# A change to a kernel

A Trainium2 kernel in raw Bass. Each change is traced through the code before it is run; then its result is given, and at the end why.

## The inputs

From the reference program:

~~~python
D_MODEL = 1024
BATCH = 1
SEQ = 128
DEPTH = 2
DEC_BATCH = 1
DEC_SEQ = 1024
PAST_LEN = 128
GRID_W = 64
HEAD_DIM = 64
D_POOL = D_MODEL // 4
D_ATTN = D_MODEL // 2
D_DELTA = D_MODEL // 4
D_MIX = D_POOL + D_ATTN + D_DELTA
POOL_WINDOWS = (2, 4, 8, 16)
N_POOL_GROUPS = 4
POOL_GROUP_DIM = D_POOL // N_POOL_GROUPS
N_Q_HEADS = D_ATTN // HEAD_DIM
N_KV_HEADS = 2
Q_PER_KV = N_Q_HEADS // N_KV_HEADS
D_KV = N_KV_HEADS * HEAD_DIM
N_DELTA_HEADS = D_DELTA // HEAD_DIM
CONV_K = 4
CHUNK = 64
Q_BLOCK = 128
ROPE_THETA = 10000.0
EPS = 1e-6
IN_WIDTHS = (D_POOL, D_POOL, D_ATTN, D_KV, D_KV, D_ATTN, 3 * D_DELTA, 2 * N_DELTA_HEADS, 2 * N_DELTA_HEADS, D_DELTA)
D_IN = sum(IN_WIDTHS)
kernel_name = "hybrid_pool_gqa_deltanet_diffusion_step"
~~~

The reference program's inputs, by name, type and shape:

~~~text
x_prompt: float32 [1, 128, 1024]
x_sample: float32 [1, 1024, 1024]
cache_attn_k: float32 [1, 2, 128, 2, 64]
cache_attn_v: float32 [1, 2, 128, 2, 64]
state_delta: float32 [1, 2, 2, 4, 64, 64]
c: float32 [1, 1024]
c_ctx: float32 [1024]
w_mod: float32 [2, 1024, 3072]
b_mod: float32 [2, 3072]
norm_pre: float32 [2, 1024]
norm_post: float32 [2, 1024]
w_in: float32 [2, 1024, 2832]
w_out: float32 [2, 1024, 1024]
pool_w: float32 [2, 4, 64, 64]
pool_scale: float32 [2, 256]
q_norm: float32 [2, 64]
k_norm: float32 [2, 64]
conv_w: float32 [2, 4, 768]
a_log: float32 [2, 2, 4]
dt_bias: float32 [2, 2, 4]
o_norm: float32 [2, 64]
~~~

## The kernel

This version passes the check below. Parts that the changes do not touch are left out, as marked.

~~~python
from contextlib import ExitStack
import math
import concourse.bass as bass
from concourse import mybir
F32 = mybir.dt.float32
F32R = mybir.dt.float32r
ALU = mybir.AluOpType
ACT = mybir.ActivationFunctionType
AX_X = mybir.AxisListType.X
AX_XY = mybir.AxisListType.XY
P = 128
DEPTH = 2
D = 1024
KD = D // P
N_LAT, N_CTX = 1024, 128
T = N_LAT + N_CTX
NT = T // P
CTX = NT - 1
GRP = 384
# ... lines 20 to 28 left out
CHUNKS = [(O_DELTA, WC, "delta"), (O_DELTA + WC, WC, "delta"), (O_DELTA + 2 * WC, WC, "delta"),
# ... lines 30 to 38 left out
N_MASK = 6
LEVELS = 6
CHUNK = 64
# ... lines 42 to 47 left out
class Sems:
    def __init__(self, nc, ctx, stage):
        self.nc, self.ctx, self.stage, self.all = nc, ctx, stage, []
    def __call__(self, name):
        s = self.ctx.enter_context(self.nc.semaphore(f"{self.stage}_{name}"))
        self.all.append(s)
        return s
def clear(nc, sems):
    with nc.Block() as block:
        @block.sync
        def _(sp):
            numbers = sorted(s.num for s in sems.all)
            first = numbers[0]
            for n, after in zip(numbers, numbers[1:] + [None]):
                if after != n + 1:
                    sp.sem_clear(range(first, n + 1))
                    first = after
# ... lines 65 to 70 left out
        last = nc.tensor.matmul(out, a_lo(i), b_hi(i), start=False, stop=(i == n - 1))
    return last
def load_x(nc, io, eng, l, t, dst, done):
    src = io["x_prompt"][0] if t == CTX else io["x_sample"][0, t * P:t * P + P, :]
# ... lines 75 to 82 stand in the diff
COLUMN_TURNS = {9: 4, 15: 6, 20: 8, 25: 10}
BORDER = 2368
W0_HOLE = 1536
def enter_memory(nc, m, l):
    with ExitStack() as ctx:
        def sb(name, shape, dt=F32):
            return ctx.enter_context(nc.sbuf_tensor(f"in_{name}_{l}", shape, dt))
        def both(name, shape):
            with nc.sbuf_tensor(f"in_{name}_{l}", shape, F32) as raw:
# ... lines 92 to 95 left out
            v["h_hi"] = sb("h_hi", [P, KD, T], F32R)
# ... lines 97 to 118 left out
            v["h_hi"] = sb("h_hi", [P, KD, T], F32R)
# ... lines 120 to 127 left out
def enter(nc, io, m, l, ctx, v, before=None):
    sem = Sems(nc, ctx, f"in{l}")
# ... lines 130 to 141 left out
    if l == 0:
        x = zf[:, 0:X_RING * D].rearrange("p (i d) -> p i d", d=D)
        xn = zf[:, X_RING * D:(X_RING + 2) * D].rearrange("p (i d) -> p i d", d=D)
        csil = zf[:, (X_RING + 2) * D:(X_RING + 2) * D + 32 * KD].rearrange("p (k c) -> p k c", c=32)
        cond = zf[:, (X_RING + 2) * D + 32 * KD:(X_RING + 2) * D + 34 * KD].rearrange("p (k c) -> p k c", c=2)
        wm = [zzf[:, 4 * D * i:4 * D * i + 4 * D].rearrange("p (k c) -> p k c", c=512) for i in range(2)]
        wg = zf[:, 0:4 * D].rearrange("p (k c) -> p k c", c=512)
        scratch = v["scratch"]
        sq = scratch[:, 0:D]
        mrow = [scratch[:, D + 512 * n:D + 512 * n + 512] for n in range(4)]
        mrow += 2 * [zf[:, X_RING * D + 512 * n:X_RING * D + 512 * n + 512] for n in range(4)]
        ss, rsq, mod = v["ss"], v["rsq"], v["mod"]
# ... lines 154 to 160 stand in the diff
    summed, root, scaled, x_turned, x_copied = (sem(n) for n in ("summed", "root", "scaled", "x_turned", "x_copied"))
    modulated, h_high, h_done, columns_read = (sem(n) for n in ("modulated", "h_high", "h_done", "columns_read"))
    w_in = [sem(f"w_in{i}") for i in range(2)]
    w1_high = sem("w1_high")
    g_out = [sem(f"g_out{i}") for i in range(3)]
    padded, lo_done, product, emptied = sem("padded"), sem("lo_done"), sem("product"), sem("emptied")
# ... lines 167 to 172 left out
    ps, h_hi, z, zc, zu = m["ps"], v["h_hi"], m["z"], m["zc"], m["zu"]
    w_dram = layer(io["w_in"], l).rearrange("(k p) n -> p k n", p=P)
    w_mod = [layer(io["w_mod"], i).rearrange("(k p) n -> p k n", p=P) for i in range(DEPTH)]
# ... lines 176 to 185 left out
    def h_low(k, tk):
        return in_h("h_lo", k, tk)
    def ring(n):
        return (n + 4 * l) % NB
    def w_parts(i):
        if l and i == 0:
            return v["first_w"], m["first_hi"], v["first_w_lo"]
        return wst[:, i % 2], w_hi[:, i % 2], w_lo[:, i % 2]
# ... lines 194 to 201 left out
    def units(kind, cols, first=False):
# ... lines 203 to 207 left out
    def products_before(i):
        return sum(len(units(kind, cols)) for _, cols, kind in CHUNKS[:i])
    first_of = {kind: products_before([k for _, _, k in CHUNKS].index(kind)) for kind in ("pool", "tokens")}
# ... lines 211 to 214 left out
    def loads_of(i):
        c0, cols, _ = CHUNKS[i]
        return [(0, c0, WC), (WC, O_BA, NBA)] if cols > WC else [(0, c0, cols)]
# ... lines 218 to 223 stand in the diff
        if l == 0:
            act.wait_ge(x_in[t % X_RING], 16 * (t // X_RING + 1))
            act.drain()
# ... lines 227 to 233 left out
    def x_root(pool, t):
        pool.wait_ge(summed, t + 1)
        nc.gpsimd.tensor_scalar(rsq[:, t:t + 1], ss[:, t:t + 1], 1.0 / D, EPS, ALU.mult, ALU.add)
        pool.drain()
        nc.gpsimd.tensor_tensor(rsq[:, t:t + 1], rsq[:, t:t + 1], m["mhalf"][:, 0:1], ALU.pow).then_inc(root, 1)
# ... lines 239 to 253 left out
    def x_copy(act, t):
        act.wait_ge(x_turned, t + 1)
        tk = slice(P * t, P * t + P)
        nc.scalar.activation(h_raw(slice(0, KD), tk), x_banks(t), ACT.Copy).then_inc(x_copied, 1)
    def modulate(dve, g, k):
        if l:
            dve.wait_ge(x_copied, 3 * g + 3)
        for tk, c in h_parts(g):
            last = nc.vector.tensor_scalar(h_raw(k, tk), h_raw(k, tk), m["scale"][:, l, k, c:c + 1],
                                           m["shift"][:, l, k, c:c + 1], ALU.mult, ALU.add)
        last.then_inc(modulated, 1)
# ... lines 265 to 272 left out
    def first_split(dve):
        raw, hi, lo = w_parts(0)
        dve.wait_ge(w_in[0], 16)
        nc.vector.tensor_copy(hi[:], raw[:])
        dve.drain()
        nc.vector.tensor_tensor(lo[:], raw[:], hi[:].bitcast(F32), ALU.subtract).then_inc(lo_done, 1)
    def sync(sp):
        def weights(i):
            if i >= 2 + l:
                sp.wait_ge(product, products_before(i - 1))
            elif l:
                before["all_multiplied"](sp)
            for at, c0, cols in loads_of(i):
                sp.dma_start(wst[:, i % 2, :, at:at + cols], w_dram[:, :, c0:c0 + cols]).then_inc(w_in[i % 2], 16)
        def gate_weights(n):
            part, half = divmod(n % 6, 2) if n >= 6 else (2, n - 4)
            if n >= 5:
                sp.wait_ge(mod_mm, n)
            c0 = D * part + 512 * half
            sp.dma_start(wg, w_mod[n // 6][:, :, c0:c0 + 512]).then_inc(wg_in, 16)
        stored = 0
        def gates(i):
            nonlocal stored
            c0, cols, kind = CHUNKS[i]
            for j, (b, g) in enumerate(units(kind, cols)):
                sp.wait_ge(emptied, products_before(i) + j + 1)
                sp.dma_start(io["gates"][GATE_BLOCK[c0] + b, :, GRP * g:GRP * g + GRP],
                             gate[:, stored % 3, :]).then_inc(g_out[stored % 3], 16)
# ... lines 301 to 307 stand in the diff
                    if i >= X_RING:
# ... lines 309 to 319 stand in the diff
            weights(2)
            gate_weights(6)
            gate_weights(7)
# ... lines 323 to 352 left out
        for i in range(3):
            sp.wait_ge(g_out[i], 16 * (stored // 3))
        sp.wait_ge(rows_out, 32)
# ... lines 356 to 364 stand in the diff
            pool.wait_ge(mod_mm, 4)
        else:
            before["all_added"](pool)
# ... lines 368 to 373 left out
        def windows(b):
# ... lines 375 to 377 left out
            pool.drain()
            half = top if b == 0 else slice(0, P)
            nc.gpsimd.tensor_tensor(wb[half, 0:UW - 3], wa[half, 0:UW - 3], wa[half, 2:UW - 1], ALU.add)
            pool.drain()
            if b == 1:
                nc.gpsimd.tensor_tensor(wa[:, 0:UW - 7], wb[:, 0:UW - 7], wb[:, 4:UW - 3], ALU.add)
                pool.drain()
                nc.gpsimd.tensor_tensor(wb[top, 0:UW - 15], wa[top, 0:UW - 15], wa[top, 8:UW - 7], ALU.add)
                pool.drain()
# ... lines 387 to 397 left out
            pool.drain()
            for s, i, u in parts():
                nc.gpsimd.tensor_tensor(u, s, u, ALU.subtract)
            pool.drain()
# ... lines 402 to 410 left out
        pool.drain()
        nc.gpsimd.tensor_tensor(ssd[:], ssd[:], m["mhalf"][:, 0:72].rearrange("p (t h) -> p t h", h=8), ALU.pow)
        pool.drain()
        nc.gpsimd.tensor_scalar(ssd[:, :, 0:4], ssd[:, :, 0:4], HD ** -0.5, None, ALU.mult)
        pool.drain()
# ... lines 416 to 428 left out
        pool.drain()
        nc.gpsimd.tensor_tensor(ssa[:], ssa[:], m["mhalf"][:, 0:90].rearrange("p (t h) -> p t h", h=10),
                                ALU.pow).then_inc(root_a, 1)
    def vector(dve, last_half=None):
        def split(i):
            raw, hi, lo = (w[:, :, 0:CHUNKS[i][1]] for w in w_parts(i))
            if l and i == 1:
                dve.wait_ge(w1_high, 1)
            else:
                dve.wait_ge(w_in[i % 2], landed(i))
                nc.vector.tensor_copy(hi, raw)
                dve.drain()
            nc.vector.tensor_tensor(lo, raw, hi.bitcast(F32), ALU.subtract).then_inc(lo_done, 1)
        def convolve(b):
# ... lines 443 to 446 left out
            for j in range(1, 4):
                dve.drain()
# ... lines 449 to 452 left out
        def decays():
# ... lines 454 to 458 left out
            dve.drain()
            nc.vector.tensor_scalar(na, sx, -1.0, None, ALU.mult)
            dve.drain()
# ... lines 462 to 464 left out
            dve.drain()
# ... lines 466 to 472 left out
            dve.drain()
            nc.vector.scalar_tensor_tensor(out=rest, in0=sp_[:, 0], scalar=-1.0, in1=m["gc"][:],
                                           op0=ALU.mult, op1=ALU.subtract)
            dve.drain()
# ... lines 477 to 481 left out
            dve.drain()
# ... lines 483 to 487 left out
        def rotary(t):
# ... lines 489 to 496 left out
            dve.drain()
# ... lines 498 to 503 left out
            for h0, h1, i in parts:
                nc.vector.tensor_tensor(q[:, h0:h1], ra[:, h0:h1],
                                        tab[:, i].unsqueeze(1).broadcast_to([P, h1 - h0, HD]), ALU.mult)
                for e in range(2):
                    nc.vector.tensor_tensor(
                        rb[:, h0:h1].rearrange("p h (d two) -> p h d two", two=2)[:, :, :, e],
                        ra[:, h0:h1].rearrange("p h (d two) -> p h d two", two=2)[:, :, :, 1 - e],
                        tab[:, 2 + i].rearrange("p (d two) -> p d two", two=2)[:, :, e].unsqueeze(1)
                        .broadcast_to([P, h1 - h0, HD // 2]), ALU.mult)
# ... lines 513 to 526 stand in the diff
            part, i = (2, 0) if n == 4 else (n // 2 - 3, 1)
            dve.wait_ge(mod_turned, n + 2)
            bias = m["b_mod"][i][:, KD * part:KD * part + KD].unsqueeze(2).broadcast_to([P, KD, 2])
            src = ps[:, 7, 0:2 * KD].rearrange("p (j c) -> p j c", c=2)
            dst = m["shift"][:, i] if part == 0 else mod[:]
            nc.vector.tensor_tensor(dst, src, bias, ALU.add).then_inc(columns_read, 1)
            if part == 0:
                return
            dve.drain()
            w = m["npre" if part == 1 else "npost"][i].unsqueeze(2).broadcast_to([P, KD, 2])
            if part == 1:
                nc.vector.scalar_tensor_tensor(out=m["scale"][:, i], in0=mod[:], scalar=1.0, in1=w, op0=ALU.add, op1=ALU.mult)
            else:
# ... lines 540 to 563 stand in the diff
                if k in (2, 3):
                    last_half(k - 2)
# ... lines 566 to 578 stand in the diff
        split(1)
        beside((4, False))
        dve.wait_ge(padded, 1)
        split(2)
# ... lines 583 to 598 left out
        for t in range(NT):
            dve.wait_ge(sq_d, t + 1)
            nc.vector.tensor_reduce(ssd[:, t, :], sqd.rearrange("p b (h d) -> p b h d", d=HD), AX_X,
                                    ALU.add).then_inc(ss_d, 1)
# ... lines 603 to 608 left out
        for t in range(NT):
            dve.wait_ge(sq_a, t + 1)
            nc.vector.tensor_reduce(ssa[:, t, :], sqa[t % 2], AX_X, ALU.add).then_inc(ss_a, 1)
# ... lines 612 to 615 left out
        for t in range(4):
            rotary(t)
        split(10)
        for t in range(4, NT):
# ... lines 620 to 640 stand in the diff
                                        m["masks"][:, M_SEL, 0:2], start=True, stop=True)
            last.then_inc(mod_turned, 1)
        def extra(n):
            if l == 0 and n in GATE_PRODUCTS:
                mod_product(GATE_PRODUCTS[n])
            if l == 0 and n in COLUMN_TURNS:
                first = COLUMN_TURNS[n]
                pe.wait_ge(mod_copied, first + 2)
                mod_turn(first, 7)
                mod_turn(first + 1, 7)
            if l == 0 and n in NEXT_PRODUCTS:
                mod_product(NEXT_PRODUCTS[n])
            if n == decay0:
                pe.wait_ge(tok_copied, NT)
                pe.wait_ge(decay_dve, 1)
                g = m["g"]
                for d in range(2):
                    nc.tensor.matmul(ps[:, 7, 36 * d:36 * d + 36].rearrange("p (t h) -> p t h", h=4),
                                     m["masks"][:, M_INCL + d, :], g[:, :, 4 * d:4 * d + 4], start=True, stop=True)
                for c in range(2):
                    last = nc.tensor.matmul(ps[:, 7, 72 + 72 * c:144 + 72 * c].rearrange("p (t h) -> p t h", h=8),
                                            m["masks"][:, M_HALF + c, :], g[:], start=True, stop=True)
                last.then_inc(decay_mm, 1)
            elif n == decay0 + 2:
                pe.wait_ge(decay_dve, 2)
                nc.tensor.transpose(ps[0:NT * 8, 6, 0:P], gc_mix[:].rearrange("p t x -> p (t x)"),
                                    m["ident"]).then_inc(rows_mm, 1)
            elif turn0 <= n < turn0 + NT:
                t = n - turn0
                if t == 0:
                    pe.wait_ge(silu_done, 6)
                    if l == 0:
                        pe.wait_ge(columns_read, 4)
                else:
                    pe.wait_ge(tok_copied, t)
                for b in range(6):
# ... lines 677 to 682 stand in the diff
                if name[0] == "x":
                    x_turn(pe, i)
                elif name[0] == "w":
                    mod_product(i)
                else:
                    mod_turn(i, 5)
        def side_by_side(g):
            _, hi, lo = w_parts(0)
            tk = slice(GRP * g, GRP * g + GRP)
# ... lines 692 to 697 left out
            for k in range(KD):
                pe.wait_ge(h_done, KD * g + k + 1)
                for a in range(2):
                    out, ch = ps[:, ring(2 * g + a), 0:GRP], slice(P * a, P * a + P)
                    nc.tensor.matmul(out, hi[:, k, ch], h_hi[:, k, tk], start=(k == 0), stop=False)
                    nc.tensor.matmul(out, hi[:, k, ch], h_low(k, tk), start=False, stop=False)
                    last = nc.tensor.matmul(out, lo[:, k, ch], h_hi[:, k, tk], start=False, stop=(k == KD - 1))
                    if k == KD - 1:
# ... lines 706 to 715 stand in the diff
                n = 2 * (T // GRP)
                continue
            for a, g in units(kind, cols, i == 0):
                if n >= NB:
                    pe.wait_ge(emptied, n - NB + 1)
                if kind == "tokens":
                    rows = slice(P * a, P * a + P)
                    last = split3(nc, ps[:, ring(n), 0:cols],
                                  lambda k: h_hi[:, k, rows], lambda k: h_low(k, rows),
                                  lambda k: hi[:, k, 0:cols], lambda k: lo[:, k, 0:cols], KD)
                else:
                    mc = min(P, cols)
# ... lines 728 to 735 stand in the diff
    def scalar(act):
        def extra(n):
            if n in silu_after:
                b = silu_after[n]
                act.wait_ge(conv_done, b + 1)
                nc.scalar.activation(zc[:, b, 0:CV], zc[:, b, 0:CV], ACT.Silu).then_inc(silu_done, 1)
            if n == decay0 - 3:
                act.wait_ge(ba_dve, 1)
                act.wait_ge(rows_in, 16)
                nc.scalar.activation(na, na, ACT.Exp)
                nc.scalar.activation(m["ea"][:], m["alog"], ACT.Exp)
                act.drain()
                nc.scalar.activation(sp_, na, ACT.Ln, bias=1.0).then_inc(ba_act, 1)
            elif n == decay0 + 1:
                act.wait_ge(decay_dve, 2)
                act.wait_ge(decay_mm, 1)
                for d in range(2):
                    nc.scalar.activation(m["eg"][:, :, 4 * d:4 * d + 4],
                                         ps[:, 7, 36 * d:36 * d + 36].rearrange("p (t h) -> p t h", h=4), ACT.Exp)
                nc.scalar.activation(m["ekd"][:], rest, ACT.Exp)
                for c in range(2):
                    for half in range(2):
                        src = ps[64 * half:64 * half + 64, 7, 72 + 72 * c:144 + 72 * c]
                        last = nc.scalar.activation(
                            m["egl"][64 * half:64 * half + 64, c].rearrange("p t d h -> p (t d h)"),
                            src.rearrange("p (x two) -> p x two", two=2)[:, :, half], ACT.Exp)
                last.then_inc(decay_act, 1)
            elif n == decay0 + 2:
                act.wait_ge(rows_mm, 1)
                nc.scalar.activation(gc_rows[:], ps[0:NT * 8, 6, 0:P], ACT.Copy).then_inc(rows_done, 1)
            elif turn0 <= n < turn0 + NT:
                t = n - turn0
                act.wait_ge(turned, t + 1)
                nc.scalar.activation(conv_tile(t, slice(0, 4)), ps[:, 6, :].rearrange("p (b c) -> p b c", c=P), ACT.Copy)
                nc.scalar.activation(conv_tile(t, slice(4, 6)), ps[:, 7, 0:256].rearrange("p (b c) -> p b c", c=P),
# ... lines 771 to 777 stand in the diff
            act.wait_ge(cleared, 2)
            for g in range(4):
                h = 64 * (g % 2)
# ... lines 781 to 783 left out
            nc.scalar.activation(csil[:, :, 0:2], cond, ACT.Silu).then_inc(csil_done, 1)
            x_square(act, 0)
            x_square(act, 1)
            for t in range(NT):
# ... lines 788 to 796 stand in the diff
                high_part(0, k)
            x_square(act, NT - 1)
            for k in range(5, KD):
                high_part(0, k)
            x_copy(act, NT - 2)
            for k in range(6):
                high_part(1, k)
# ... lines 804 to 806 left out
            raw, hi, _ = w_parts(1)
            act.wait_ge(w_in[1], landed(1))
            nc.scalar.activation(hi[:, :, 0:WC], raw[:, :, 0:WC], ACT.Copy).then_inc(w1_high, 1)
# ... lines 810 to 813 left out
        for i, (c0, cols, kind) in enumerate(CHUNKS):
            for a, g in units(kind, cols, i == 0):
                act.wait_ge(product, n + 1)
# ... lines 817 to 853 left out
POOL_BANKS = (0, 1, 2, 3, 6, 7)
def turn_tile(j):
    return CTX if j == 0 else j - 1
def scan_chunk(s, d):
    j, c2 = s // 2, s % 2
# ... lines 859 to 867 left out
def mix_and_project(nc, io, m, l, more):
    with ExitStack() as ctx:
        sem = Sems(nc, ctx, f"delta{l}")
        def sb(name, shape):
            return place_in.enter_context(nc.sbuf_tensor(f"delta_{name}_{l}", shape, F32))
# ... lines 873 to 875 left out
        m["of"] = of_memory.enter_context(nc.sbuf_tensor(f"of_{l}", [P, NT, 256], F32))
# ... lines 877 to 882 left out
        D = both("D", [P, 2, 2, CHUNK])
# ... lines 884 to 893 left out
        ps, local, of = m["ps"], m["local"], m["of"]
# ... lines 895 to 922 left out
        def heads(bank, off=0):
# ... lines 924 to 932 left out
        with nc.Block() as block:
            @block.sync
            def _(sp):
                def row_terms(j):
                    if j >= 3:
                        sp.wait_ge(gb_add, 2 * (j - 2))
                    for c in range(2):
                        sp.dma_start(GB[rows(c), j % 3], io["gc_rows"][c, turn_tile(j)].rearrange("x i -> (x i)")
                                     .partition_broadcast(CHUNK)).then_inc(gb_in[j % 3], 16)
                row_terms(0)
                row_terms(1)
                for d in range(2):
                    sp.dma_start(S[d][:, 2], layer(io["state_delta"], l)[4 * HD * d:4 * HD * d + 4 * HD, :]
                                 .rearrange("(pair x) v -> x pair v", x=P)).then_inc(s_in, 16)
                for j in range(2, STEPS):
                    row_terms(j)
                attn["cache"](sp)
                for d in range(2):
                    sp.wait_ge(s_done[d], 2)
                    sp.dma_start(layer(io["new_state"], l)[4 * HD * d:4 * HD * d + 4 * HD, :]
                                 .rearrange("(pair x) v -> x pair v", x=P), S[d][:, S_CTX]).then_inc(state_out_done, 16)
                sp.wait_ge(state_out_done, 32)
                attn["sync"](sp)
                out["sync"](sp, nxt)
                if nxt:
                    nxt["sync"](sp)
            @block.gpsimd
            def _(pool):
# ... lines 961 to 991 left out
                def first_level(j):
# ... lines 993 to 997 left out
                    pool.drain()
# ... lines 999 to 1022 left out
            def _(pe):
# ... lines 1024 to 1050 left out
                def phase(j, name):
# ... lines 1052 to 1058 left out
                    elif name == "gram":
                        pe.wait_ge(kq_out, j + 1)
                        for n in range(2):
                            for c in range(2):
                                for par in range(2):
                                    tk = slice(CHUNK * c, CHUNK * c + CHUNK)
# ... lines 1065 to 1128 left out
                for n in range(2 * (T // GRP)):
# ... lines 1130 to 1132 left out
                    bank = POOL_BANKS[n]
# ... lines 1134 to 1184 left out
            def _(act):
                def copy(dst, src, done):
                    nc.scalar.activation(dst, src, ACT.Copy).then_inc(done, 1)
                def phase(j, name):
                    t, jj = turn_tile(j), j % 2
                    if name == "kq":
                        act.wait_ge(kq_mm, j + 1)
                        copy(KQ[:, jj], ps[:, 4, :].rearrange("p (x c) -> p x c", c=P), kq_out)
                    elif name == "ex":
                        for d in range(2):
                            act.wait_ge(gb_add, 2 * j + d + 1)
                            nc.scalar.activation(D[d][:], D[d][:], ACT.Exp).then_inc(d_exp, 1)
                    elif name[0] == "x":
                        for d in range(2):
                            act.wait_ge(x_mm[d], 5 * j + int(name[1]))
                            copy(X[d][:], heads(d), x_out[d])
                    elif name in ("uw0", "uw1"):
                        d = int(name[2])
                        act.wait_ge(uw_mm[d], j + 1)
                        copy(UW[d][:], ps[:, 6 + d, :].rearrange("p (x h e) -> p x h e", x=2, h=4), uw_out[d])
                    elif name in ("gpq0", "gpq1"):
                        d = int(name[3])
                        act.wait_ge(gqp_mm[d], j + 1)
                        out = token_blocks(t, slice(0, 6)) if d == 0 else gq1[:, t]
                        copy(out.rearrange("p (c x) y -> p c x y", c=2)[:, :, 0:2],
                             ps[:, 6:8, 0:2 * P].rearrange("p c (x y) -> p c x y", y=P), gq_out[d])
                    elif name == "au":
                        act.wait_ge(au_mm, j + 1)
                        copy(of[:, t, :], ps[:, 6, 0:256], au_out)
                def pooled(n):
                    act.wait_ge(pool_mm, n + 1)
                    nc.scalar.activation(m["pbr"][:, n // 3, GRP * (n % 3):GRP * (n % 3) + GRP], ps[:, POOL_BANKS[n], 0:GRP], ACT.Copy,
                                         scale=m["psc"][l][:, n // 3:n // 3 + 1]).then_inc(pool_out, 1)
                nc.scalar.activation(warm[:], m["ident"][:, 0:1], ACT.Exp)
                phase(0, "kq")
                for n in range(2):
                    pooled(n)
                phase(0, "ex")
                for n in range(2, 6):
                    pooled(n)
                delta_order(phase, ("kq", "ex"))
                attn["scalar"](act, out, nxt)
                if nxt:
                    nxt["scalar"](act)
            @block.vector
            def _(dve):
                def phase(j, name):
                    t, jj = turn_tile(j), j % 2
                    if name == "gb":
# ... lines 1234 to 1239 left out
                        dve.drain()
# ... lines 1241 to 1304 left out
def attention_slots():
# ... lines 1306 to 1319 left out
    for p, b in enumerate(BASE):
        end = b + STEPS_OF[p] - 1
        at = end + (1 if p == 0 else 3)
# ... lines 1323 to 1335 left out
def attention(nc, io, m, l, ctx, memory, au_out, o_out, state_out_done):
    sem = Sems(nc, ctx, f"attn{l}")
    def sb(name, shape, dt=F32):
        return memory.enter_context(nc.sbuf_tensor(f"attn_{name}_{l}", shape, dt))
# ... lines 1340 to 1349 left out
        sem(n) for n in ("ones_done", "k_high", "k_split", "k_turned", "k_act", "k_copied", "q_high"))
# ... lines 1351 to 1356 left out
    ps, z, br, of = m["ps"], m["z"], m["br"], m["of"]
# ... lines 1358 to 1381 left out
        c0 = 256 * g + P * hp
# ... lines 1383 to 1491 left out
                nc.gpsimd.tensor_tensor(oss, oss, m["mhalf"][:, 0:36].rearrange("p (t h) -> p t h", h=4),
                                        ALU.pow).then_inc(o_root, 1)
# ... lines 1494 to 1499 left out
        def copied(what, dst, src, scale=1.0):
# ... lines 1501 to 1607 left out
    def tensor(pe, out, nxt):
        def work(item):
            if item[0] == "hi":
                query_turn(pe, *item[1:])
            elif item[0] == "lo":
                _, p, i = item
# ... lines 1614 to 1619 left out
            elif item[0] == "max":
                _, p, i, blk = item
                n, g = call_number[p, i, blk], i if p == 0 else PAIRS[p][1]
                bank = call_bank(n)
# ... lines 1624 to 1653 left out
                        last = nc.tensor.matmul(ps[HD * e:HD * e + HD, 7, :], m["ones"][:, 0:HD], src[:, e], start=(n == 0),
                                                stop=(n == len(parts) - 1))
# ... lines 1656 to 1663 left out
        def scores(n):
            p, kt = ATTN_STEPS[n]
            k = key_tile(p, kt)
            ks = slice(P * k, P * k + P)
# ... lines 1668 to 1702 left out
    def vector(dve, out, nxt):
        def maximum(p, i, blk):
            n, a = call_number[p, i, blk], ASKS.index((p, i))
            bank = call_bank(n)
# ... lines 1707 to 1715 left out
        def work(item):
            if item[0] == "max":
                maximum(*item[1:])
            elif item[0] == "recip":
                _, p, i = item
# ... lines 1721 to 1739 left out
            elif item[0] == "gate":
# ... lines 1741 to 1745 left out
                else:
                    k, c0, w = gate_columns(item)
# ... lines 1748 to 1754 left out
            elif item[0] == "osum":
                dve.wait_ge(o_sq, 1)
                nc.vector.tensor_reduce(oss, osq[:].rearrange("p t (h d) -> p t h d", d=HD), AX_X,
                                        ALU.add).then_inc(o_ss, 1)
            elif item[0] == "oscale":
# ... lines 1760 to 1762 left out
                nc.vector.tensor_tensor(o, o, oss[:, t].unsqueeze(2).broadcast_to([P, 4, HD]), ALU.mult).then_inc(o_ready, 1)
# ... lines 1764 to 1777 left out
    def first_columns_gated(eng):
        eng.wait_ge(gated, max(gate_items.index(("gate", 4)), gate_items.index(("gate", 5, 2))) + 1)
# ... lines 1780 to 1803 left out
def project_out(nc, io, m, l, ctx, attn, more):
    sem = Sems(nc, ctx, f"out{l}")
    def sb(name, shape, dt=F32):
        return ctx.enter_context(nc.sbuf_tensor(f"out_{name}_{l}", shape, dt))
    def both(name, shape):
        with nc.sbuf_tensor(f"out_{name}_{l}", shape, F32) as raw:
# ... lines 1810 to 1832 left out
    product, summed, root, scaled, added = (sem(n) for n in ("product", "summed", "root", "scaled", "added"))
    ps, br = m["ps"], m["br"]
# ... lines 1835 to 1857 left out
    def all_multiplied(eng):
        eng.wait_ge(product, NT + 1)
# ... lines 1860 to 1909 left out
    def scalar(act, copy_last_sum, nxt):
# ... lines 1911 to 1914 left out
        def squares(t):
            act.wait_ge(product, t + 1)
# ... lines 1917 to 1920 left out
            if t == NT - 1:
                nc.scalar.activation(y[t % 2][:, 0:512], ps[:, out_bank(t), :], ACT.Square, accum_out=half[:, 0:1])
                act.wait_ge(product, t + 2)
# ... lines 1924 to 1943 left out
    def gpsimd(pool, nxt):
        for t in range(NT):
            pool.wait_ge(summed, t + 1)
            if t == NT - 1:
                nc.gpsimd.tensor_tensor(ss[:, t:t + 1], half[:, 0:1], half[:, 1:2], ALU.add)
                pool.drain()
            nc.gpsimd.tensor_scalar(rs[:, t:t + 1], ss[:, t:t + 1], 1.0 / D, EPS, ALU.mult, ALU.add)
            pool.drain()
            nc.gpsimd.tensor_tensor(rs[:, t:t + 1], rs[:, t:t + 1], m["mhalf"][:, 0:1], ALU.pow).then_inc(root, 1)
            if t < NT - 1:
                pool.wait_ge(scaled, t + 1)
                pool.wait_ge(x_in[t % 2], 16 * (t // 2 + 1))
                nc.gpsimd.tensor_tensor(y[t % 2], y[t % 2], x[:, t % 2, :], ALU.add).then_inc(added, 1)
            if nxt:
                nxt["x_root"](pool, t)
    def vector(dve, normalize_last, nxt):
        def scale(t):
# ... lines 1961 to 1964 left out
        def last_half(i):
            t, part = NT - 1, slice(512 * i, 512 * i + 512)
# ... lines 1967 to 1971 left out
            dve.drain()
            nc.vector.tensor_tensor(y[t % 2][:, part], y[t % 2][:, part], x[:, t % 2, part], ALU.add).then_inc(added, 1)
# ... lines 1974 to 2007 left out
    def tensor(pe, last_sum, nxt):
        def products(t, k, halves):
            c0 = P * t
# ... lines 2011 to 2018 left out
        for t in range(NT):
# ... lines 2020 to 2023 left out
            if t == NT - 1:
                for i in range(2):
# ... lines 2026 to 2029 left out
                    last.then_inc(product, 1)
# ... lines 2031 to 2039 left out
            last.then_inc(product, 1)
# ... lines 2041 to 2045 left out
def build(nc, io):
    with ExitStack() as ctx:
        def sb(name, shape, dt=F32):
            return ctx.enter_context(nc.sbuf_tensor(name, shape, dt))
        m = {}
        masks = m["masks"] = sb("masks", [P, N_MASK, P])
        m["ident"] = masks[:, M_ID, :]
        m["mhalf"] = sb("mhalf", [P, 96])
        m["ps"] = ctx.enter_context(nc.psum_tensor("ps", [P, 8, 512], F32))
# ... lines 2055 to 2060 left out
        cols, rows = m["cols"], m["rows"]
# ... lines 2062 to 2066 left out
        with nc.sbuf_tensor("first_hi", [P, KD, WC], F32R) as first_hi:
# ... lines 2068 to 2070 left out
        with nc.sbuf_tensor("zz", [P, zw], F32) as zz:
            pass
        b_lo = sb("b_lo", [P, zw], F32R)
        m["b_lo"] = b_lo[:, 0:KD * T].rearrange("p (k t) -> p k t", t=T)
        m["br"] = zz[:, 0:6 * T].rearrange("p (k t) -> p k t", t=T)
# ... lines 2076 to 2092 stand in the diff
                @block.sync
                def _(sp):
                    first["sync"](sp)
                @block.gpsimd
                def _(pool):
                    first["gpsimd"](pool)
                @block.vector
                def _(dve):
                    first["vector"](dve)
                @block.tensor
                def _(pe):
                    first["tensor"](pe)
                @block.scalar
                def _(act):
                    first["scalar"](act)
            clear(nc, first["sems"])
        for l in range(DEPTH):
            more = enter_memory(nc, m, l + 1) if l + 1 < DEPTH else None
            with ExitStack() as part:
                with nc.sbuf_tensor(f"pbr_{l}", [P, 2, T], F32) as pbr:
# ... lines 2113 to 2115 left out
def shape_constants():
# ... lines 2117 to 2119 left out
    masks = [j == i, same & (j <= i), same & (j >= i)]
    masks += [(j < 64) & (i >= 0), (j >= 64) & (i >= 0), (j % 32 == i) & (i < 2)]
    masks = np.stack(masks, axis=1).astype(np.float32)
    j, i = np.arange(P)[:, None] % CHUNK, np.arange(CHUNK)[None, :]
    local = [j == i, np.where(j <= i, 0.0, -1e30), np.where(j >= i, 0.0, -1e30)]
# ... lines 2125 to 2129 left out
    local = np.stack([np.asarray(x, np.float32) for x in local], axis=1)
# ... lines 2131 to 2143 left out
def kernel(x_prompt, x_sample, cache_attn_k, cache_attn_v, state_delta, c, c_ctx, w_mod, b_mod, norm_pre, norm_post,
# ... lines 2145 to 2165 left out
    io = {n: nc.dram_tensor(f"in_{n}", v.shape, mybir.dt.from_np(v.dtype), kind="ExternalInput").ap() for n, v in arrays.items()}
    outs = {"y": (DEPTH, T, D), "new_k": (DEPTH, P, NKV * HD), "new_v": (DEPTH, P, NKV * HD),
            "new_state": (DEPTH, 2 * NDH * HD, HD)}
    for n, shape in outs.items():
        io[n] = nc.dram_tensor(f"out_{n}", shape, F32, kind="ExternalOutput").ap()
    io["gates"] = nc.dram_tensor("gates", (KD, P, T), F32, kind="Internal").ap()
    io["gc_rows"] = nc.dram_tensor("gc_rows", (2, NT, 8, CHUNK), F32, kind="Internal").ap()
# ... lines 2173 to 2178 left out
~~~

## The check

Each version is built for the chip and then run in the instruction-level simulator with its race detector on. The run must end, and the outputs must be finite and agree with the reference within bounds. A version can fail by a data race, a semaphore race, a deadlock, NaN or inf, wrong values, a read of memory that it has not written, or a refusal by the build. The simulator fills memory that was never written with NaN and refuses most reads of bytes that still belong to an earlier tile. The race detector takes semaphore waits and drains, with what follows from them, as order. Queue order serves between TensorE's matmuls and transposes, except in the row-tile case below; on another engine it does not order a compute instruction's write after an earlier compute instruction's read, whatever the distance. It also counts as data races, when nothing orders them, two engines on one PSUM bank and 32-partition quadrant, reads included; two matmuls from different row tiles of one tiling mode into one bank and quadrant; and two Pool instructions in which different Q7 cores both read or both write the same 16 partitions, the cores being counted from each operand's start partition. A wait on an engine's compute instruction covers its earlier compute instructions. Most reads of SBUF or PSUM bytes last written under another tensor's name are refused, padding included.

## Change 1, to the kernel above

~~~diff
--- before.py
+++ after.py
@@ -75,8 +75,10 @@
     if l:
         src = layer(io["y"], l - 1)[t * P:t * P + P, :]
     eng.dma_start(dst, src).then_inc(done, 16)
-LOADS = ["x0", "x1", "x2", "x3", "w0", "w1", "x4", "x5", "x6", "i0", "w2", "x7", "x8", "w3", "i1"]
-HEAD = ["x0", "x1", "x2", "x3", "w0", "x4", "w1", "c0", "x5", "x6", "c1", "w2", "x7", "x8", "c2", "w3", "c3"]
+LOADS = ["x0", "m0", "x1", "x2", "x3", "w0", "x4", "x5", "x6", "i0", "x7", "x8", "w2", "w1", "w3", "i1"]
+HEAD = ["x0", "x1", "x2", "x3", "w0", "x4", "x5", "c0", "x6", "x7", "x8", "w2", "c2"]
+MOD_ORDER = [0, 2, 1, 3]
+KH2 = KD // 2
 X_RING = 4
 GATE_PRODUCTS = {3: 4, 7: 5}
 NEXT_PRODUCTS = {10: 6, 13: 7, 16: 8, 19: 9, 21: 10, 23: 11}
@@ -154,7 +156,8 @@
     else:
         xn, ss, rsq = before["xn"], before["ss_next"], before["rsq_next"]
     x_in = [sem(f"x_in{i}") for i in range(X_RING)] if l == 0 else []
-    wm_in = [sem(f"wm_in{i}") for i in range(2)] if l == 0 else []
+    wm_in = [[sem(f"wm_in{i}{h}") for h in range(2)] for i in range(2)] if l == 0 else []
+    const_in, local_in = (sem("const_in"), sem("local_in")) if l == 0 else (None, None)
     cond_in, vec_in, rows_in, poolw_in, wg_in = (sem(n) for n in ("cond_in", "vec_in", "rows_in", "poolw_in", "wg_in"))
     cleared, csil_done, mod_mm, mod_copied, mod_turned = (
         sem(n) for n in ("cleared", "csil_done", "mod_mm", "mod_copied", "mod_turned"))
@@ -218,6 +221,12 @@
     def landed(i):
         return 16 * sum(len(loads_of(j)) for j in range(i % 2, i + 1, 2))
     silu_after = {8: 0, 10: 1, 14: 2, 16: 3, 20: 4, 22: 5}
+    def h_order(g, k):
+        if l:
+            return KD * g + k + 1
+        return KH2 * (T // GRP) * (k // KH2) + KH2 * g + k % KH2 + 1
+    def mod_place(n):
+        return MOD_ORDER.index(n) if n < 4 else n
     def conv_tile(t, blocks):
         return zc[:, blocks, cv_col(t):cv_col(t) + P]
     def x_square(act, t):
@@ -301,7 +310,6 @@
                 stored += 1
         if l == 0:
             sp.dma_start(cond, io["cond"]).then_inc(cond_in, 16)
-            sp.dma_start(m["cols"][:], io["cols"].rearrange("l p c -> p l c")).then_inc(vec_in, 16)
             for name in LOADS:
                 i = int(name[1])
                 if name[0] == "x":
@@ -309,11 +317,18 @@
                         sp.wait_ge(scaled, i - X_RING + 1)
                     load_x(nc, io, sp, l, i, x[:, i % X_RING, :], x_in[i % X_RING])
                 elif name[0] == "w":
-                    if i >= 2:
-                        sp.wait_ge(mod_mm, i - 1)
-                    sp.dma_start(wm[i % 2], w_mod[0][:, :, 512 * i:512 * i + 512]).then_inc(wm_in[i % 2], 16)
+                    at = mod_place(i)
+                    if at >= 2:
+                        sp.wait_ge(mod_mm, at - 1)
+                    for h in range(2):
+                        ks = slice(KH2 * h, KH2 * h + KH2)
+                        sp.dma_start(wm[at % 2][:, ks, :], w_mod[0][:, ks, 512 * i:512 * i + 512]).then_inc(wm_in[at % 2][h], 16)
+                elif name[0] == "m":
+                    sp.dma_start(m["masks"][:], io["masks"]).then_inc(const_in, 16)
+                    sp.dma_start(m["cols"][:], io["cols"].rearrange("l p c -> p l c")).then_inc(vec_in, 16)
                 else:
                     weights(i)
+            sp.dma_start(m["local"][:], io["local"]).then_inc(local_in, 16)
             sp.wait_ge(scaled, NT)
             gate_weights(4)
             gate_weights(5)
@@ -356,9 +371,13 @@
         sp.wait_ge(poolw_in, 64)
         if l:
             before["stored"](sp)
+        else:
+            sp.wait_ge(local_in, 16)
     def gpsimd(pool):
         if l == 0:
+            nc.gpsimd.memset(m["mhalf"][:], -0.5)
             nc.gpsimd.memset(csil, 0.0).then_inc(cleared, 1)
+            pool.drain()
             nc.gpsimd.memset(m["poolw"][:], 0.0).then_inc(cleared, 1)
             for t in range(NT):
                 x_root(pool, t)
@@ -513,14 +532,32 @@
             dve.drain()
             nc.vector.tensor_tensor(q, q, rb, ALU.add)
         def mod_row(n):
-            dve.wait_ge(mod_mm, n + 1)
-            nc.vector.tensor_copy(mrow[n], ps[:, 6 + n % 2, :]).then_inc(mod_copied, 1)
-        def mod_columns(part, bank):
-            return (ps[:, bank, 2 * KD * part:2 * KD * part + 2 * KD].rearrange("p (j c) -> p j c", c=2),
-                    m["b_mod"][0][:, KD * part:KD * part + KD].unsqueeze(2).broadcast_to([P, KD, 2]))
+            dve.wait_ge(mod_mm, mod_place(n) + 1)
+            nc.vector.tensor_copy(mrow[n], ps[:, 6 + mod_place(n) % 2, :]).then_inc(mod_copied, 1)
+        def mod_columns(part, h):
+            c, j = 2 * KD * part + KD * h, KD * part + KH2 * h
+            return (ps[:, 5, c:c + KD].rearrange("p (j c) -> p j c", c=2),
+                    m["b_mod"][0][:, j:j + KH2].unsqueeze(2).broadcast_to([P, KH2, 2]))
+        def columns_of(h):
+            ks = slice(KH2 * h, KH2 * h + KH2)
+            dve.wait_ge(mod_turned, 2 * h + 2)
+            nc.vector.tensor_tensor(m["shift"][:, 0, ks], *mod_columns(0, h), ALU.add)
+            nc.vector.tensor_tensor(mod[:, ks], *mod_columns(1, h), ALU.add)
+            dve.drain()
+            nc.vector.scalar_tensor_tensor(out=m["scale"][:, 0, ks], in0=mod[:, ks], scalar=1.0,
+                                           in1=m["npre"][0][:, ks].unsqueeze(2).broadcast_to([P, KH2, 2]), op0=ALU.add, op1=ALU.mult)
+            dve.drain()
+        def prepared(blocks):
+            modulate(dve, *blocks[0])
+            for n, block in enumerate(blocks):
+                if n + 1 < len(blocks):
+                    modulate(dve, *blocks[n + 1])
+                low_part(*block)
+        def half_blocks(h, groups):
+            return [(g, k) for g in groups for k in range(KH2 * h, KH2 * h + KH2)]
         def low_part(g, k):
             tk = slice(GRP * g, GRP * g + GRP)
-            dve.wait_ge(h_high, KD * g + k + 1)
+            dve.wait_ge(h_high, h_order(g, k))
             nc.vector.tensor_tensor(h_low(k, tk), h_raw(k, tk), h_hi[:, k, tk].bitcast(F32),
                                     ALU.subtract).then_inc(h_done, 1)
         def next_columns(n):
@@ -540,24 +577,24 @@
                 nc.vector.tensor_tensor(m["gcol"][:, i], mod[:], w, ALU.mult)
             dve.drain()
         if l == 0:
+            nc.vector.memset(m["ones"], 1.0)
             for name in HEAD:
                 i = int(name[1])
                 if name[0] == "x":
                     x_scale(dve, i)
                 elif name[0] == "c":
                     mod_row(i)
-                if name == "x6":
+                if name == "x8":
                     split(0)
             dve.wait_ge(vec_in, 16)
-            dve.wait_ge(mod_turned, 4)
             dve.wait_ge(x_copied, NT)
-            nc.vector.tensor_tensor(m["shift"][:, 0], *mod_columns(0, 5), ALU.add)
-            nc.vector.tensor_tensor(mod[:], *mod_columns(1, 5), ALU.add)
-            dve.drain()
-            nc.vector.scalar_tensor_tensor(out=m["scale"][:, 0], in0=mod[:], scalar=1.0,
-                                           in1=m["npre"][0].unsqueeze(2).broadcast_to([P, KD, 2]), op0=ALU.add, op1=ALU.mult)
-            dve.drain()
-            groups = range(T // GRP)
+            columns_of(0)
+            prepared(half_blocks(0, (0, 1)))
+            mod_row(1)
+            prepared(half_blocks(0, (2,)))
+            mod_row(3)
+            columns_of(1)
+            prepared(half_blocks(1, range(T // GRP)))
         else:
             for k in range(KD):
                 low_part(0, k)
@@ -566,13 +603,7 @@
             x_scale(dve, NT - 1)
             for k in range(KD):
                 low_part(1, k)
-            groups = (2,)
-        for g in groups:
-            modulate(dve, g, 0)
-            for k in range(KD):
-                if k + 1 < KD:
-                    modulate(dve, g, k + 1)
-                low_part(g, k)
+            prepared([(2, k) for k in range(KD)])
         def beside(*rows):
             for n, columns in rows if l == 0 else ():
                 next_columns(n) if columns else mod_row(n)
@@ -620,21 +651,22 @@
             rotary(t)
     def tensor(pe):
         def mod_product(n):
-            if n < 4:
-                pe.wait_ge(wm_in[n % 2], 16 * (n // 2 + 1))
-            else:
+            at = mod_place(n)
+            if n >= 4:
                 pe.wait_ge(wg_in, 16 * (n - 3))
-            if n >= 2:
-                pe.wait_ge(mod_copied, n - 1)
+            if at >= 2:
+                pe.wait_ge(mod_copied, at - 1)
             if n >= 7 and n % 2:
                 pe.wait_ge(columns_read, (n - 5) // 2)
-            w = wm[n % 2] if n < 4 else wg
+            w = wm[at % 2] if n < 4 else wg
             for k in range(KD):
+                if n < 4 and k % KH2 == 0:
+                    pe.wait_ge(wm_in[at % 2][k // KH2], 16 * (at // 2) + 16)
                 q = 32 * (k % 4)
-                last = nc.tensor.matmul(ps[q:q + 32, 6 + n % 2, :], csil[:, k, :], w[:, k, :], start=(k < 4), stop=(k >= 4))
+                last = nc.tensor.matmul(ps[q:q + 32, 6 + at % 2, :], csil[:, k, :], w[:, k, :], start=(k < 4), stop=(k >= 4))
             last.then_inc(mod_mm, 1)
         def mod_turn(n, bank):
-            pe.wait_ge(mod_copied, n + 1)
+            pe.wait_ge(mod_copied, mod_place(n) + 1)
             col = 8 * n if n < 4 else 8 * (n % 2)
             for j in range(4):
                 last = nc.tensor.matmul(ps[:, bank, col + 2 * j:col + 2 * j + 2], mrow[n][:, P * j:P * j + P],
@@ -677,6 +709,7 @@
                     last = nc.tensor.transpose(ps[:, 6 + b // 4, P * (b % 4):P * (b % 4) + P], conv_tile(t, b), m["ident"])
                 last.then_inc(turned, 1)
         if l == 0:
+            pe.wait_ge(const_in, 16)
             pe.wait_ge(csil_done, 1)
             for name in HEAD:
                 i = int(name[1])
@@ -706,10 +739,44 @@
                         last.then_inc(product, 1)
                 if g < 2 and k == 1:
                     x_turn(pe, NT - 2 + g)
+        def by_halves():
+            _, hi, lo = w_parts(0)
+            def part(u, k):
+                a, g = u % 2, u // 2
+                out, ch, tk = ps[:, ring(u), 0:GRP], slice(P * a, P * a + P), slice(GRP * g, GRP * g + GRP)
+                pe.wait_ge(h_done, h_order(g, k))
+                nc.tensor.matmul(out, hi[:, k, ch], h_hi[:, k, tk], start=(k == 0), stop=False)
+                nc.tensor.matmul(out, hi[:, k, ch], h_low(k, tk), start=False, stop=False)
+                last = nc.tensor.matmul(out, lo[:, k, ch], h_hi[:, k, tk], start=False, stop=(k == KD - 1))
+                if k == KD - 1:
+                    last.then_inc(product, 1)
+            def together(g, ks):
+                for k in ks:
+                    part(2 * g, k)
+                    part(2 * g + 1, k)
+            together(0, range(KH2))
+            mod_product(1)
+            together(1, range(KH2))
+            mod_product(3)
+            mod_turn(1, 5)
+            for k in range(KH2):
+                part(4, k)
+            mod_turn(3, 5)
+            together(0, range(KH2, KD))
+            together(1, range(KH2, KD))
+            extra(3)
+            for k in range(KH2, KD):
+                part(4, k)
+            for k in range(KD):
+                part(5, k)
         n = 0
         for i, (c0, cols, kind) in enumerate(CHUNKS):
             pe.wait_ge(lo_done, i + 1)
             _, hi, lo = w_parts(i)
+            if l == 0 and i == 0:
+                by_halves()
+                n = 2 * (T // GRP)
+                continue
             if l and i == 0:
                 for g in range(T // GRP):
                     side_by_side(g)
@@ -728,8 +795,7 @@
                     ch, tk = slice(P * a, P * a + mc), slice(GRP * g, GRP * g + GRP)
                     last = split3(nc, ps[0:mc, ring(n), 0:GRP],
                                   lambda k: hi[:, k, ch], lambda k: lo[:, k, ch],
-                                  lambda k: h_hi[:, k, tk], lambda k: h_low(k, tk), KD,
-                                  (lambda k: pe.wait_ge(h_done, KD * g + k + 1)) if n in (0, 2, 4) else None)
+                                  lambda k: h_hi[:, k, tk], lambda k: h_low(k, tk), KD)
                 last.then_inc(product, 1)
                 extra(n)
                 n += 1
@@ -771,7 +837,7 @@
                                      ACT.Copy).then_inc(tok_copied, 1)
         def high_part(g, k):
             tk = slice(GRP * g, GRP * g + GRP)
-            act.wait_ge(modulated, KD * g + k + 1)
+            act.wait_ge(modulated, h_order(g, k))
             nc.scalar.activation(h_hi[:, k, tk], h_raw(k, tk), ACT.Copy).then_inc(h_high, 1)
         if l == 0:
             act.dma_start(m["rows"][:], layer(io["rows"], l).partition_broadcast(P)).then_inc(rows_in, 16)
@@ -788,9 +854,10 @@
                 if t + 2 < NT:
                     x_square(act, t + 2)
                 x_copy(act, t)
-            for g in range(T // GRP):
-                for k in range(KD):
-                    high_part(g, k)
+            for h in range(2):
+                for g in range(T // GRP):
+                    for k in range(KH2 * h, KH2 * h + KH2):
+                        high_part(g, k)
         else:
             before["all_multiplied"](act)
             for k in range(5):
@@ -2076,17 +2143,6 @@
         m["zc"] = zz[:, 0:6 * CW].rearrange("p (b c) -> p b c", c=CW)
         m["zu"] = zz[:, 6 * CW:zw].rearrange("p (b c) -> p b c", c=UW)
         m["zz"] = zz
-        const_in = ctx.enter_context(nc.semaphore("const_in"))
-        with nc.Block() as block:
-            @block.sync
-            def _(sp):
-                sp.dma_start(masks[:], io["masks"]).then_inc(const_in, 16)
-                sp.dma_start(m["local"][:], io["local"]).then_inc(const_in, 16)
-                sp.wait_ge(const_in, 32)
-            @block.vector
-            def _(dve):
-                nc.vector.memset(m["mhalf"][:], -0.5)
-                nc.vector.memset(m["ones"], 1.0)
         with ExitStack() as part:
             first = enter(nc, io, m, 0, part, enter_memory(nc, m, 0))
             with nc.Block() as block:
~~~

### Trace

1. Hunks in order.
- LOADS and HEAD are reordered, and MOD_ORDER and KH2 = 4 are new.
- wm_in becomes 2x2 semaphores; const_in and local_in are new.
- h_order and mod_place are new.
- SP: half-loads into wm, masks/cols moved to "m0", local loaded late.
- End of sync: a wait on local_in.
- Pool: memset of mhalf plus a drain.
- DVE: mod_row, mod_columns (bank 5), columns_of, prepared, low_part; head and tail recast.
- PE: mod_product in banks 6/7, mod_turn, a const_in wait, by_halves in ring banks.
- ACT: high_part counts and order.
- build: the constants block is removed.

2. The removed block carried masks, local, mhalf and ones, plus its wait on const_in.
- masks: PE now does `pe.wait_ge(const_in, 16)` before its HEAD, so x_turn, mod_turn and later transposes follow it.
- mhalf: Pool writes it, drains, then x_root reads it on Pool. Both operands start at partition 0, so each Q7 core reads the partitions it wrote.
- local: SP waits on local_in before its stream ends. The printed reader is in mix_and_project, a later Block.
- ones: the printed reader is attention on PE, also a later Block.
- cols: DVE still does `dve.wait_ge(vec_in, 16)` before columns_of.
The moved constants are all written before their printed readers.

3. Slots and semaphores of the modulation weights. mod_place gives 0→0, 2→1, 1→2, 3→3.
- w0 goes to slot 0 and w2 to slot 1, with no wait.
- w1 (at=2) goes to slot 0 after mod_mm>=1, which is product 0 done.
- w3 (at=3) goes to slot 1 after mod_mm>=2, which is product 2 done.
- PE waits wm_in[at%2][h] >= 16, 16, 32, 32.
The second DMA on each semaphore is issued only after PE consumed the first, so no partial count of two DMAs can mix. This matters because the Trainium skill's DMA page warns that shared in-flight semaphores fill early.

4. Row buffers. DVE runs mod_row 0, 2, 1, 3, so mod_copied reaches 1, 2, 3, 4. mod_turn waits mod_place(n)+1, giving 1, 2, 3, 4 for rows 0, 2, 1, 3.
Banks 6 + at%2:
- product 0 in 6, product 2 in 7;
- product 1 in 6 after mod_copied>=1 (row 0 out);
- product 3 in 7 after >=2 (row 2 out);
- product 4 in 6 after >=3 (row 1 out).
No PE write meets a DVE read of the same bank.

5. Columns in bank 5. Turn n writes columns 8n..8n+7. columns_of(0) reads 0..7 and 16..23, which are turns 0 and 2, after mod_turned>=2. columns_of(1) reads 8..15 and 24..31, turns 1 and 3, after >=4. start=True on a later turn clears bits and not data, per the Trainium skill's PSUM page, so earlier columns survive.
Can mod_turn(1, 5) collide with DVE's read in columns_of(0)? It waits mod_copied>=3, from mod_row(1), which follows columns_of(0) and its drains on DVE. Closed.
Shapes: shift[:, 0, ks], mod[:, ks] and the PSUM slice are all [P, 4, 2]. Each add has one PSUM and one SBUF input, which is legal on VectorE. The drain before the scale instruction covers its read of mod.

6. Unit banks. ring(u) is u % NB. NB's definition is left out; if it is 6, unit 5 writes bank 5. Could its start come before DVE reads columns_of(1)? Its k=0 wait is only h_done>=9, which alone would not suffice. Earlier on PE, together(0, range(4, 8)) waits h_order(0, 4) = 12+0+0+1 = 13. That increment is low_part(0, 4), which DVE issues after columns_of(1) and its drain. The wait orders the access. Units 0..4 open different banks, so interleaving their accumulation groups is safe. The x transposes in such banks are read by x_copy, and DVE waits x_copied>=NT before any h_done.

7. Counts of h blocks. h_order: (0,0)=1, (0,3)=4, (1,0)=5, (2,3)=12, (0,4)=13, (1,4)=17, (2,7)=24. DVE's modulate and low_part go half 0 groups 0,1, then group 2, then half 1 groups 0..2: the same sequence. ACT loops h, g, k: the same. For l=1 the formula is the old KD*g+k+1, and prepared over group 2 emits the same sequence of instructions as the old loop. Within a prepared list modulate(next) precedes low_part(current), so ACT always has its input.

8. Deadlock trace.
- SP: x4 waits scaled 1, x8 waits scaled 5; x7, x8 and w2 precede the first mod_mm wait.
- DVE: c0 needs product 0, which PE issues before x4; c2 needs product 2, which PE issues after x8. split(0) needs i0, loaded before x7.
- PE: lo_done>=1 comes from split(0). together(0) takes h_done 1..4. mod_product(1) needs w1, released by mod_mm>=1. together(1) takes 5..8, produced before DVE's mod_row(1) waits mod_mm 3. mod_product(3) needs w3, released by mod_mm>=2. mod_turn(1) needs mod_copied 3. Unit 4's first half takes 9..12, which DVE makes before mod_row(3). mod_turn(3) needs mod_copied 4, with mod_mm 4 already given. columns_of(1) then yields 13..24.
- extra(3): product 4 needs wg_in 16; SP reaches it after w3, i1, local and scaled NT. gate_weights(5) waits mod_mm 5, product 4 itself.
No cycle.

9. Product order. together(0, 4..7) ends with units 0 and 1, then 2, 3, then 4, then 5: increments 1..6 in the order ACT expects. Of the six extra calls, the printed dictionaries act only on 3; decay0 and turn0 are defined in lines left out.

10. wm lies in zzf and zc lies in zz, so do late products 1 and 3 still read bytes that the first chunk's results overwrite? The first product increment comes after mod_product(3) on PE, and a wait on it covers earlier PE work. Pool's padding waits mod_mm>=4, which is product 3 finishing last in MOD_ORDER. Closed.

11. mrow[1] and mrow[3] lie in scratch and now live on while ACT writes h_hi and DVE writes h_low. Formerly every turn preceded those writes. Does scratch share bytes with h_hi or h_lo? The allocation lines of enter_memory are left out, and nothing printed shows an overlap. split(1), a later writer, follows columns_of(1) on DVE, hence both turns. Gate products after product increments also follow turn 3. This place stays open only on unseen lines.

12. Weighing. Every printed wait matches a reordered increment, PSUM reuse is ordered, and no cycle appears. The riskiest new access is unit 5's start in bank 5 against columns_of(1), closed by the wait for h_done 13 in `together(0, range(KH2, KD))`. The remaining doubt is where scratch lies; were it under h_hi, a data race would come first. The forecast is a pass.

Verdict before the run: it passes the check (chance of passing: 75 in 100).

### Result

The version passed the check. It also gave the right result on a Trainium2 chip.

## Why change 1 passed

A near version failed with a semaphore race:

~~~text
SemaphoreRace: PE (I-825) waits for semaphore $104 in0_wm_in0 >= 16, which can be met by SP (I-59) (incremented it to 16) and also by SP (I-60) (incremented it to 32): on hardware the wait may pass after either.
~~~

From that version to this one:

~~~diff
--- before.py
+++ after.py
@@ -157,5 +157,5 @@
         xn, ss, rsq = before["xn"], before["ss_next"], before["rsq_next"]
     x_in = [sem(f"x_in{i}") for i in range(X_RING)] if l == 0 else []
-    wm_in = [sem(f"wm_in{i}") for i in range(2)] if l == 0 else []
+    wm_in = [[sem(f"wm_in{i}{h}") for h in range(2)] for i in range(2)] if l == 0 else []
     const_in, local_in = (sem("const_in"), sem("local_in")) if l == 0 else (None, None)
     cond_in, vec_in, rows_in, poolw_in, wg_in = (sem(n) for n in ("cond_in", "vec_in", "rows_in", "poolw_in", "wg_in"))
@@ -323,5 +323,5 @@
                     for h in range(2):
                         ks = slice(KH2 * h, KH2 * h + KH2)
-                        sp.dma_start(wm[at % 2][:, ks, :], w_mod[0][:, ks, 512 * i:512 * i + 512]).then_inc(wm_in[at % 2], 16)
+                        sp.dma_start(wm[at % 2][:, ks, :], w_mod[0][:, ks, 512 * i:512 * i + 512]).then_inc(wm_in[at % 2][h], 16)
                 elif name[0] == "m":
                     sp.dma_start(m["masks"][:], io["masks"]).then_inc(const_in, 16)
@@ -662,5 +662,5 @@
             for k in range(KD):
                 if n < 4 and k % KH2 == 0:
-                    pe.wait_ge(wm_in[at % 2], 32 * (at // 2) + 16 * (k // KH2) + 16)
+                    pe.wait_ge(wm_in[at % 2][k // KH2], 16 * (at // 2) + 16)
                 q = 32 * (k % 4)
                 last = nc.tensor.matmul(ps[q:q + 32, 6 + at % 2, :], csil[:, k, :], w[:, k, :], start=(k < 4), stop=(k >= 4))
~~~

The easiest place to break is the split of each modulation weight load into two DMAs, sent back to back with no wait between them. Both halves land in one slot, and PE starts on the first half while the second may still be in flight.

The line that keeps it right gives each slot and half its own semaphore: `wm_in = [[sem(f"wm_in{i}{h}") for h in range(2)] for i in range(2)]`. PE waits `wm_in[at % 2][k // KH2]` for 16 (at 0 and 1) or 32 (at 2 and 3). The second DMA on a semaphore goes out only after `sp.wait_ge(mod_mm, at - 1)`: w1 after product 0, w3 after product 2. PE had then waited for the first DMA on both halves, so one increment alone can meet each wait.

In the near version both halves raised `wm_in[at % 2]`. The message names PE I-825 waiting for `in0_wm_in0` >= 16, which SP I-59 or I-60 could meet. The rule comes from the message. The Trainium skill's DMA page gives the reason: engines finish independently, so two DMAs in flight on one semaphore can fill the count before the first has landed. The near version on a chip: not run.

The trace in hindsight. Step 3 decided it: it matched each half-load to its own semaphore, recounted the waits as 16, 16, 32, 32, and found that the second DMA follows PE's use of the first. That is the very point the near run breaks.

The recount agrees on h_order (13 for block (0, 4), 24 for (2, 7)), the bank 5 columns and the product order.

Step 6 took NB as 6 by supposition, and its account of the x banks rests on left-out lines. Step 11 left open whether scratch shares bytes with h_hi or h_lo. The pass settles that the simulator reports no race there; it does not show the layout.

To carry over. When one load is split into several DMAs that are in flight together and waited for one by one, check that each has its own semaphore, and that a semaphore's next increment is ordered after the consumer's wait for its previous DMA, or after that DMA's own increment.
